# A change to a kernel

A Trainium2 kernel in raw Bass. Each change is traced through the code before it is run; then its result is given, and at the end why.

## The inputs

From the reference program:

~~~python
D_MODEL = 1024
BATCH = 1
SEQ = 512
DEPTH = 1
GRID_W = 64
CTX_LEN = 256
HEAD_DIM = 64
ATTN_Q_HEADS = 8
ATTN_KV_HEADS = 2
ATTN_GROUP = ATTN_Q_HEADS // ATTN_KV_HEADS
WINDOW = 128
ATTN_BLOCK = 128
ROPE_BASE = 10000.0
DN_HEADS = 8
DN_HEAD_DIM = 64
CONV_W = 3
CHUNK = 64
N_DIR = 2
D_FF = 4 * D_MODEL
EPS = 1e-6
NEG_INF = -1e30
ATTN_WIDTH = ATTN_Q_HEADS * HEAD_DIM
KV_WIDTH = ATTN_KV_HEADS * HEAD_DIM
DN_WIDTH = DN_HEADS * DN_HEAD_DIM
IN_SPLITS = (ATTN_WIDTH, KV_WIDTH, KV_WIDTH, DN_WIDTH, DN_WIDTH, DN_WIDTH, DN_WIDTH,
             N_DIR * DN_HEADS, N_DIR * DN_HEADS, D_MODEL, D_MODEL)
IN_WIDTH = 4 * DN_WIDTH + ATTN_WIDTH + 2 * KV_WIDTH + 2 * N_DIR * DN_HEADS + 2 * D_MODEL
DEPTH_2 = 2
POOL_WIDTH = 512
POOL_WINDOWS = (2, 4, 8, 16)
POOL_GROUPS = len(POOL_WINDOWS)
POOL_GC = POOL_WIDTH // POOL_GROUPS
N_HEADS = 4
V_DIM = 2 * HEAD_DIM
QK_WIDTH = N_HEADS * 2 * HEAD_DIM
ATTN_WIDTH_2 = N_HEADS * V_DIM
MIX_WIDTH = POOL_WIDTH + ATTN_WIDTH_2
def setup_inputs(seed=0):
    out = dict(first_inputs(seed))
    for name, value in second_inputs(seed + 1).items():
        if name != "x":
            out[name + "_2"] = value
    return out
def setup_inputs(seed=0):
    import zlib
    import numpy as np
    out = dict(_drawn_inputs(seed))
    spreads = {}
    factors = {'ctx': 3.89,
     'g_norm1': 2.672,
     'q_norm_g': 8.0,
     'k_norm_g': 8.0,
     'attn_sink': 8.0,
     'dn_norm_g': 5.29,
     'g_mix_2': 7.854,
     'g_mlp_2': 4.124,
     'lam_q2_2': 5.594,
     'g_subln_2': 22.165}
    for name, (base, spread) in spreads.items():
        noise = np.random.default_rng([zlib.crc32(name.encode()), seed]).standard_normal(out[name].shape)
        drawn = base * np.exp(spread * noise) if base else spread * noise
        out[name] = __import__('jax').numpy.asarray(drawn.astype(out[name].dtype))
    for name, factor in factors.items():
        out[name] = (out[name] * factor).astype(out[name].dtype)
    return out
~~~

## The kernel

This version passes the check below. Parts that the changes do not touch are left out, as marked.

~~~python
from contextlib import ExitStack
from itertools import cycle
import numpy as np
import concourse.bass as bass
from concourse import mybir
F32 = mybir.dt.float32
F32R = mybir.dt.float32r
BF16 = mybir.dt.bfloat16
ALU = mybir.AluOpType
ACT = mybir.ActivationFunctionType
AXX = mybir.AxisListType.X
P = 128
KT = 8
T = 512
TC = 256
# ... lines 16 to 32 left out
    at, out = 0, {}
# ... lines 34 to 37 left out
class Sig:
    def __init__(self, handle):
        self.handle, self.n, self.at, self.counting = handle, 0, {}, True
    def __call__(self, name=None, by=1):
        self.n += by
        self.at[name] = self.n
        return self.handle, by
    def also(self, name):
        self.at[name] = self.n
# ... lines 47 to 53 left out
class Banks:
    def __init__(self, views, by):
        self.views, self.by, self.at = views, by, {}
        self.restart()
    def restart(self):
        self.n, self.tenant, self.use = 0, [None] * 8, range(8)
    def take(self, name, among=None, width=1):
        among = list(among or self.use)
        b = among[self.n % len(among)]
        self.n += 1
        old = {self.tenant[x] for x in range(b, b + width)} - {None}
        for x in range(b, b + width):
            self.tenant[x] = name
        self.at[name] = b
        return [s[o] for o in sorted(old, key=str) for s in self.by if o in s.at]
# ... lines 69 to 73 left out
def build(nc, I, out):
    ctx = ExitStack()
    with ctx:
# ... lines 77 to 80 left out
        hi, lo = sig("piece_hi"), sig("piece_lo")
        acc = sig("tensor_done")
# ... lines 83 to 92 left out
        hh = sb("hh", [P, 2, KT, T], F32R)
# ... lines 94 to 100 left out
        rs = sb("rs", [P, T])
        sq = sb("sq", [P, 2, T])
        mi = sb("mi", [P, 16])
        REST = 18432
# ... lines 105 to 111 left out
        gg, yy = region([("gg", [P, 2, KT, T], F32R), ("yy", [P, 2, KT, T], F32R)])
        ar2, _, hc2, ctx2 = region([("ar2", [P, REST - 6144], F32), ("gap2", [P, 8], F32),
                                    ("hc2", [P, 2, KT, TC], F32R), ("ctx2", [P, KT, TC], F32)])
        g2, _, gc2 = region([("g2", [P, 2, KT, T], F32R), ("gapc", [P, 8], F32), ("gc2", [P, 2, KT, TC], F32R)])
        psum = [ctx.enter_context(nc.psum_tensor(f"ps{i}", [P, 1024], F32)) for i in range(4)]
        ps = Banks(psum, (act, dve))
# ... lines 118 to 125 left out
        def Q(name):
            a, w = po[name]
            return par1[:, a:a + w]
# ... lines 129 to 133 left out
        def pair(tile, k, sl=slice(None)):
            return tile[:, 0, k, sl], tile[:, 1, k, sl]
        def of(tile, at=0, sl=slice(None)):
            return lambda k: pair(tile, at + k, sl)
        def col(v, k):
            return v[:, k:k + 1]
# ... lines 140 to 156 left out
        def dense(name, src, kt=KT, cols=512, pk=KT, pc=128):
            s = comes(name, src, kt * cols)
            wv = raw[:, s, 0:kt * cols].rearrange("p (k c) -> p k c", k=kt)
            for k in range(0, kt, pk):
                for c in range(0, cols, pc):
                    pieces.append((name, s, wv[:, k:k + pk, c:c + pc], pk, pc))
# ... lines 163 to 175 left out
        for i in range(4):
            dense(f"w1{i}", I["w_1"][i])
# ... lines 178 to 181 left out
        dense("dz", I["w_1"][4])
        let_go("scr2")
        ada1 = hold("ada1")
        dense("mg0", I["w_mg"][0], cols=384)
        let_go("scr")
        for i in range(1, 8):
            dense(f"mg{i}", I["w_mg"][i], cols=384)
        for i in range(2):
            dense(f"out{i}", I["w_out"][i])
        let_go("ada1")
        def mlp_blocks(tag, w1, w2):
            for q in range(4):
                for n, w in (("u", w1), ("d", w2)):
                    for i in range(2):
                        dense(f"{tag}{n}{2 * q + i}", w[2 * q + i])
        tile_piece = {}
        def columns(name, slot, tiles_of):
            wv = raw[:, slot, :].rearrange("p (k c) -> p k c", k=KT)
            for c, tile in tiles_of:
                tile_piece[tile] = len(pieces)
# ... lines 202 to 212 stand in the diff
            c = comes(f"{tag}c", w[2], 4096)
            columns(f"{tag}c", c, [(0, (l, "q", 3)), (1, (l, "u", 2)), (2, (l, "u", 1)), (3, (l, "u", 0))])
        mlp_blocks("m0", I["w_mlp1"], I["w_mlp2"])
        slot2, soft2 = [None, None], [None, None]
        ada_slot = None
        for l in range(2):
            in_blocks(l, I[f"w_in2_{l}"])
            dense(f"o{l}0", I[f"w_out2_{l}"][0])
            let_go(f"att{l}")
            let_go(f"mix{l}")
            dense(f"o{l}1", I[f"w_out2_{l}"][1])
            if l == 0:
                ada_slot = hold("ada_slot")
            mlp_blocks(f"m{l + 1}", I[f"w_m1_{l}"], I[f"w_m2_{l}"])
            if l == 0:
                let_go("ada_slot")
        load_slot = {x[0]: x[1] for x in loads}
        load_before = {x[0]: x[4] for x in loads}
        first = {}
        for n, x in enumerate(pieces):
            first.setdefault(x[0], n)
        final = {x[0]: n for n, x in enumerate(pieces)}
        def w_of(n):
            _, _, _, pk, pc = pieces[n]
            return [ws[:, n % WSN, h, 0:pk * pc].rearrange("p (k c) -> p k c", k=pk) for h in range(2)]
        def sync_x(e, i):
            e.dma_start(xT[:, 4 * i:4 * i + 4, :], I["xT"][:, 4 * i:4 * i + 4, :]).then_inc(*come[f"x{i}"]("in", 16))
        def sync_loads(e):
            sync_x(e, 0)
            for name, k, src, w, before in loads:
# ... lines 243 to 246 left out
                if before in final:
                    e.wait_ge(*lo[final[before]])
                elif before is not None:
                    e.wait_ge(*(dve if before in ("ada1", "mix0", "mix1", "ada_slot") else acc)[before])
                if src is not None:
                    e.dma_start(raw[:, k, 0:w], src).then_inc(*raw_in[k](name, 16))
        done = {"hi": 0, "lo": 0}
        def split_hi(e, upto):
            while done["hi"] <= min(upto, len(pieces) - 1):
                n = done["hi"]
                done["hi"] += 1
                e.wait_ge(*raw_in[pieces[n][1]][pieces[n][0]])
                if n >= WSN:
                    e.wait_ge(*acc["used", n - WSN])
                e.activation(w_of(n)[0], pieces[n][2], ACT.Copy).then_inc(*hi(n))
        def split_lo(e, upto):
            while done["lo"] <= min(upto, len(pieces) - 1):
                n = done["lo"]
                done["lo"] += 1
                e.wait_ge(*hi[n])
                h, l = w_of(n)
                e.tensor_tensor(l, pieces[n][2], h.bitcast(F32), ALU.subtract).then_inc(*lo(n))
# ... lines 269 to 280 left out
        def pe_piece(e, n):
            e.wait_ge(*hi[n])
            e.wait_ge(*lo[n])
            h, l = w_of(n)
            return lambda k: (h[:, k, :], l[:, k, :])
        def pe_tile(e, n, groups, kt=KT, middle=None):
            lhs = pe_piece(e, n)
            for i, (name, rhs, w, ready) in enumerate(groups):
                for t in ps.take(name):
                    e.wait_ge(*t)
                product(e, ps[name][:, 0:w], lhs, rhs, kt, name, ready, middle if i == len(groups) - 1 else None)
            acc.also(("used", n))
        def pe_tiles(e, ns, names, rhs, w, order, ready):
            lhs = [pe_piece(e, n) for n in ns]
            for name in names:
                for t in ps.take(name):
                    e.wait_ge(*t)
            for i, k in order:
                e.wait_ge(*dve[ready, k])
                (lh, ll), (rh, rl) = lhs[i](k), rhs(k)
                o = ps[names[i]][:, 0:w]
                e.matmul(o, lh, rh, start=k == 0, stop=False)
                e.matmul(o, lh, rl, start=False, stop=False)
                m = e.matmul(o, ll, rh, start=False, stop=k == KT - 1)
                if k == KT - 1:
                    m.then_inc(*acc(names[i]))
        by_feature = [(i, k) for k in range(KT) for i in range(2)]
# ... lines 308 to 329 left out
        def dve_silu_c(e, tag, c, u, o, waits):
# ... lines 331 to 333 left out
            e.scalar_tensor_tensor(u, c, 0.0, u, ALU.min, ALU.subtract).then_inc(*dve((tag, "u2")))
# ... lines 335 to 388 left out
        def pe_stat(e, tag, n, bufs, among=None):
            for t in ps.take((tag, "st"), among):
                e.wait_ge(*t)
            e.wait_ge(*dve[tag, "sum", KT - 2])
            e.matmul(ps[tag, "st"][:, 0:n], ones[:, :], bufs[0], start=True, stop=False)
            e.wait_ge(*act[tag, "sq", KT - 1])
            e.matmul(ps[tag, "st"][:, 0:n], ones[:, :], bufs[1], start=False, stop=True).then_inc(*acc((tag, "st")))
        def act_root(e, name, o, src, scale):
            e.activation(o, src, ACT.Ln, scale=scale, bias=eps[0:o.shape[0], :]).then_inc(*act(name))
            e.wait_ge(*act.prev())
            e.activation(o, o, ACT.Exp, scale=-0.5).then_inc(*act((name, "root")))
        def act_rms(e, tag, n, o):
            e.wait_ge(*acc[tag, "st"])
            act_root(e, (tag, "st"), o, ps[tag, "st"][:, 0:n], 1.0 / 1024)
            act.also((tag, "rs"))
# ... lines 404 to 407 left out
        def act_norm(e, tag, bv, dst, bufs, ks=range(KT)):
            for k in ks:
                e.wait_ge(*dve[tag, "y", k])
                e.activation(dst[:, 0, k, :], bufs[k % 4], ACT.Identity, bias=bv(k)).then_inc(*act((tag, "hi", k)))
# ... lines 412 to 417 stand in the diff
            for k in range(KT + 2):
                yield
                if k < KT:
                    if k >= 4:
                        e.wait_ge(*dve[tag, k - 4])
                    e.scalar_tensor_tensor(bufs[k % 4], x[:, k, :], av(k), r, ALU.mult, ALU.mult).then_inc(
                        *dve((tag, "y", k)))
                if k >= 2:
                    e.wait_ge(*act[tag, "hi", k - 2])
                    e.scalar_tensor_tensor(dst[:, 1, k - 2, :], bufs[(k - 2) % 4], bv(k - 2),
                                           dst[:, 0, k - 2, :].bitcast(F32), ALU.add, ALU.subtract).then_inc(
                        *dve((tag, k - 2)))
        def act_head(e, name, dst, src, s, square, waits=()):
# ... lines 431 to 433 left out
            i = e.activation(dst, src, ACT.Copy)
# ... lines 435 to 438 left out
            e.activation(s, src, ACT.Square).then_inc(*act(name))
# ... lines 440 to 466 left out
        A1, A1c, A2, A2c = (mvec[:, 8 * i:8 * i + 8] for i in range(4))
# ... lines 468 to 553 left out
        def dve_first_gain(e, o, i, j):
            e.wait_ge(*dve["mod", i])
            e.scalar_tensor_tensor(o[:, 4 * i - 8:4 * i - 4], mod[:, 4 * i:4 * i + 4, j], 1.0,
                                   Q("gn1")[:, 4 * i - 8:4 * i - 4], ALU.add, ALU.mult).then_inc(*dve(("gain", i, j)))
        def vector_in(e):
            def y(k):
                if k >= 4:
                    e.wait_ge(*dve["x1", k - 4])
                e.scalar_tensor_tensor(bufs_x[k % 4], xT[:, k, :], gain1(k), rs[:, :], ALU.mult, ALU.mult).then_inc(
                    *dve(("x1", "y", k)))
            def low(k):
                e.wait_ge(*act["x1", "hi", k])
                e.scalar_tensor_tensor(hh[:, 1, k, :], bufs_x[k % 4], sh1(0)(k), hh[:, 0, k, :].bitcast(F32), ALU.add,
                                       ALU.subtract).then_inc(*dve(("x1", k)))
# ... lines 568 to 574 left out
            e.wait_ge(*act["x1", "rs"])
# ... lines 576 to 612 left out
        def pe_first_part(e, name, k):
            n, src, w, ready = first_tiles[name]
            if k == 0:
                e.wait_ge(*hi[n])
                e.wait_ge(*lo[n])
# ... lines 618 to 628 left out
        def pe_v_turn(e):
            for name, src, tiles, at in (("vt", "v", 4, 0), ("vtc", "vc", 2, 512)):
                e.wait_ge(*act[src])
# ... lines 632 to 687 left out
        def dve_conv(e, n, m, j, k, dst):
            w, src, c = Q("convw"), ps[n, m, k], dst.shape[1]
# ... lines 690 to 698 left out
        def scalar_qkv(e):
# ... lines 700 to 707 left out
            e.activation(ea, Q("alog")[0:32, :], ACT.Exp).then_inc(*act("ea"))
            for i, (name, x, n) in enumerate(ab_x):
                e.wait_ge(*acc[name])
                e.activation(x, ps[name][0:48, 0:n], ACT.Identity, bias=Q("dtb")[0:48, :]).then_inc(*act(name))
# ... lines 712 to 742 left out
        def vector_qkv(e):
# ... lines 744 to 746 left out
            e.tensor_scalar(qg8, Q("qg"), 0.125, None, ALU.mult).then_inc(*dve("qg8"))
            e.tensor_scalar(Q("convw"), Q("convw"), 0.5, None, ALU.mult).then_inc(*dve("convw"))
            e.wait_ge(*dve["convw"])
            for i, (name, x, n) in enumerate(ab_x):
                s = ab_s[i]
                e.wait_ge(*act[name, "sp"])
                e.scalar_tensor_tensor(x[32:48, :], x[32:48, :], 0.0, s[32:48, :], ALU.min, ALU.subtract).then_inc(
# ... lines 754 to 871 left out
        def pe_flow_part(e, f, k, banks):
            i, g = flows[f]
            n, m, _, _, dst = flow(f)
            if k == 0:
                if g == 0:
                    e.wait_ge(*hi[7 + i])
                    e.wait_ge(*lo[7 + i])
# ... lines 879 to 919 left out
        def act_attention_exp(e, j):
# ... lines 921 to 927 left out
            e.activation(es, Q("sink")[:, h:h + 1], ACT.Exp, bias=nm).then_inc(*act(("a1e", j)))
# ... lines 929 to 978 left out
        def dve_masks(e):
            e.wait_ge(*acc[load_before["att"]])
# ... lines 981 to 983 left out
            e.tensor_scalar(nsink, Q("sink"), -1.0, None, ALU.mult).then_inc(*dve("nsink"))
# ... lines 985 to 1050 left out
        def vector_gates(e):
            e.wait_ge(*acc["gate"])
            e.wait_ge(*dve[("q", 3), "end"])
            e.tensor_copy(rs[:, 0:192], ps_gate()).then_inc(*dve("gate"))
        def vector_decays(e):
# ... lines 1056 to 1058 left out
            e.tensor_tensor(flat(tail), ps_decay(96, 192), flat(Gc), ALU.subtract).then_inc(*dve("decay"))
# ... lines 1060 to 1074 left out
        def pe_tokens(e, i):
            src, srcc, _, n2 = turned[i]
# ... lines 1077 to 1354 left out
        def vector_delta(e):
# ... lines 1356 to 1359 left out
            e.wait_ge(*(lo[final[before]] if before in final else acc[before]))
# ... lines 1361 to 1371 left out
        def dve_step(e, s, step):
            A, V, Xt, IT = tA[s % 2], tV[s % 2], tXt[s % 3], tIT[s % 3]
            latent = s >= 4
            if step == "differences":
                e.wait_ge(*acc["g", s])
                e.tensor_tensor(sD, rowb(Gc, s), head8(("g", s)), ALU.subtract).then_inc(*dve(("g", s)))
# ... lines 1378 to 1381 left out
            elif step == "to queries" and latent:
                e.tensor_tensor(by_way(IT), masks("mincl"), by_way(sD), ALU.subtract).then_inc(*dve(("ITa", s)))
                dve.also(("differences", s))
            elif step == "A":
                e.wait_ge(*act["E", s])
                e.wait_ge(*acc["kk", s])
                kk = keys_by(("kk", s), 0) if latent else by_way(head8(("kk", s)))
                e.tensor_tensor(by_way(A), by_way(A), kk, ALU.mult).then_inc(*dve(("kk", s)))
                e.wait_ge(*dve.prev())
                e.tensor_tensor(A, A, rowb(bet, s), ALU.mult).then_inc(*dve(("A", s)))
            elif step == "qk" and latent:
                e.wait_ge(*act["IT", s])
                e.tensor_tensor(by_way(IT), by_way(IT), keys_by(("kk", s), 1), ALU.mult).then_inc(*dve(("qk", s)))
                dve.also(("kk", s))
            elif step == "first":
# ... lines 1397 to 1401 left out
                e.tensor_tensor(Xt, i64b, Xt, ALU.subtract).then_inc(*dve(("Xt", s, 0)))
# ... lines 1403 to 1406 left out
            elif step[0] == "z":
                l = int(step[1])
                e.wait_ge(*acc["z", s, l])
                e.tensor_tensor(by_parity(Xt), by_parity(Xt), wide8(("z", s, l)), ALU.subtract).then_inc(*dve(("z", s, l)))
                dve.also(("Xt", s, l))
            elif step == "ks":
# ... lines 1413 to 1421 left out
                e.tensor_tensor(sR, sVb, sR, ALU.subtract).then_inc(*dve(("R", s)))
# ... lines 1423 to 1466 left out
        def gpsimd_delta(e):
            before = load_before["scr"]
            e.wait_ge(*(lo[final[before]] if before in final else acc[before]))
# ... lines 1470 to 1506 left out
        def gpsimd_weights(e, t):
            if t > 1:
                e.wait_ge(*dve["modulated1", t - 2])
            e.dma_start(wada1[t % 2], I["w_ada1"][:, t, :]).then_inc(*wada_in[t % 2](("first", t), 16))
        def dve_modulate(e, t):
            e.wait_ge(*wada_in[t % 2]["first", t])
# ... lines 1513 to 1518 left out
        sz, yd = part(10240, 4, T), part(8192, 4, T)
        def tensor_merge(e):
# ... lines 1521 to 1523 left out
            for r in range(4):
                for t in ps.take(("yd", r)):
                    e.wait_ge(*t)
                e.wait_ge(*dve["of"])
# ... lines 1528 to 1531 left out
                m.then_inc(*acc(("yd", r)))
            acc.also("scr")
            ps.use = range(8)
            for mt in range(8):
                n = first[f"mg{mt}"]
                pe_tile(e, n, [(("ga", mt), of(hh), T, None)])
                pe_tile(e, n + 1, [(("gd", mt), of(hh), T, None)])
                pe_pair(e, n + 2, [(("ba", mt), 0, None if mt else "gga"), (("bd", mt), 4, None if mt else "ggd")])
        def pe_pair(e, n, groups):
            lhs = pe_piece(e, n)
            for name, h0, ready in groups:
                for t in ps.take(name):
                    e.wait_ge(*t)
                product(e, ps[name], lambda k: lhs(h0 + k), of(gg, h0), 4, name, ready)
            acc.also(("used", n))
        def scalar_merge(e):
            silu = act_silu_c(e, "silu_c1", cb1, junk1, [come["cb"]["c1"]])
            for _ in range(3):
                next(silu)
            meet(e, act, "delta")
            e.wait_ge(*dve["ssum"])
            act_root(e, "of", ssum, ssum, 1.0 / 64)
            next(silu, None)
            table(e, SET_SIGMOID)
            for m in range(4):
                split_hi(e, first["dz"] + m + 2)
                e.wait_ge(*acc["dz", m])
# ... lines 1559 to 1564 stand in the diff
                split_hi(e, first[f"mg{mt}"] + 4)
                if mt:
                    e.wait_ge(*dve["yy", mt - 1])
                e.wait_ge(*acc["ga", mt])
                e.activation(sq[:, 0, :], ps["ga", mt], ACT.Sigmoid).then_inc(*act(("ga", mt)))
# ... lines 1570 to 1574 left out
        def vector_merge(e):
# ... lines 1576 to 1580 left out
            next(silu)
            e.wait_ge(*act["of", "root"])
            e.tensor_tensor(of_o, of_o, ssum.rearrange("p (x o) -> p x o", o=1).to_broadcast([P, 32, 64]),
                            ALU.mult).then_inc(*dve("of"))
            next(silu, None)
            tiles = iter(range(32))
            for m in range(4):
                split_lo(e, first["dz"] + m + 2)
                e.wait_ge(*act["sz", m])
                e.tensor_tensor(sz[:, m, :], sz[:, m, :], ps["dz", m], ALU.mult).then_inc(*dve(("dz", m)))
# ... lines 1591 to 1604 stand in the diff
                split_lo(e, first[f"mg{mt}"] + 3)
                dve_modulate(e, next(tiles))
                split_lo(e, first[f"mg{mt}"] + 4)
                e.wait_ge(*act["ga", mt])
                e.wait_ge(*acc["ba", mt])
                e.tensor_tensor(sq[:, 0, :], sq[:, 0, :], ps["ba", mt], ALU.mult).then_inc(*dve(("ba", mt)))
                dve_modulate(e, next(tiles))
# ... lines 1612 to 1617 left out
                e.tensor_tensor(yy[:, 1, mt, :], sq[:, 0, :], yy[:, 0, mt, :].bitcast(F32), ALU.subtract).then_inc(
                    *dve(("yy", mt)))
                dve_modulate(e, next(tiles))
            e.wait_ge(*dve.prev())
            dve_gain(e, A2, mod, 4, 0, Q("gn2"))
            dve.also("ada1")
        SQX = [sq[:, i, :] for i in range(2)]
        SQC = [rs[:, 0:TC], rs[:, TC:T]]
# ... lines 1626 to 1629 left out
        def pe_row_stat(e, tag, row):
            j, _, _, _, w, bufs, bank = row
            pe_stat(e, (*tag, j), w, bufs, (bank,))
# ... lines 1633 to 1653 left out
        def modulation(l, at, n, at_weights, share):
# ... lines 1655 to 1673 left out
            def vector(e):
                silu = dve_silu_c(e, tag, cb, u, cb, [come["cb"][l]])
                todo = list(enumerate(jobs))
                for half in range(128):
                    if half in (7, 11):
                        next(silu, None)
                    n_ops = share(half // 2)[half % 2] if half >= 16 else 0
                    for i, (t, j) in todo[:n_ops]:
# ... lines 1682 to 1686 left out
                        if i == len(jobs) - 1:
                            dve.also(("mods", l))
                            if l:
                                dve.also("ada_slot")
# ... lines 1691 to 1695 left out
        def dve_gains2(e, l):
            md = mods[:, 1 + l, :, :]
            e.wait_ge(*dve["mods", l])
            dve_gain(e, A1, md, 1, 0, Q2("gmix", l))
            dve_gain(e, A1c, md, 1, 1, Q2("gmix", l))
            dve_gain(e, A2, md, 4, 0, Q2("gmlp", l))
# ... lines 1702 to 1707 stand in the diff
            by_size = rows_[::-1]
            def tensor(e, ready):
                beside = aside[3](e) if aside and len(aside) > 3 else iter(())
                for j, h, hid, x, w, bufs, bank in by_size:
                    n = start("u", 0)
                    pe_tiles(e, [n, n + 1], [(tag, "u", 0, m, j) for m in range(2)], of(h), w, by_feature, ready[j])
                for m in range(2):
                    acc.also(("used", start("u", 0) + m))
                for q in range(4):
                    for m in range(8):
                        next(beside, None)
                        if m + 8 * q < 2:
                            continue
                        pe_tile(e, start("u", q) + m, [((tag, "u", q, m, j), of(h), w, None)
                                                       for j, h, hid, x, w, bufs, bank in rows_])
                    for m in range(8):
                        next(beside, None)
                        end = q == 3 and m == 7
                        if end and final:
                            hid = rows_[0][2]
                            pe_tile(e, start("d", q) + m, [((tag, "d", q, m, t), of(hid, 0, TOKENS[t]), TC, None)
                                                           for t in range(2)], middle=lambda: pe_end_stat(e, 0))
                            pe_end_stat(e, 1)
                            return
                        pe_tile(e, start("d", q) + m,
                                [((tag, "d", q, m, j), of(hid), w, (tag, "hid", q, j) if m == 0 else None)
                                 for j, h, hid, x, w, bufs, bank in (by_size if end else rows_)],
# ... lines 1735 to 1741 stand in the diff
                for q in range(4):
                    for m in range(8):
                        split_hi(e, start("u", q) + m + 2)
                        for j, h, hid, x, w, bufs, bank in rows_:
                            r = sq[:, (m + j) % 2, 0:w]
                            e.wait_ge(*acc[tag, "u", q, m, j])
                            i = (8 * q + m) * len(rows_) + j
# ... lines 1749 to 1754 left out
                        next(beside, None)
                    for m in range(8):
                        split_hi(e, start("d", q) + m + 2)
                        if final and q == 3:
                            act_end(e, m, split=m == 7)
                        elif q == 3:
# ... lines 1761 to 1766 stand in the diff
                for q in range(4):
                    for m in range(8):
                        split_lo(e, start("u", q) + m + 2)
                        for row in rows_:
                            j, h, hid, x, w, bufs, bank = row
                            r = sq[:, (m + j) % 2, 0:w]
                            i = (8 * q + m) * len(rows_) + j
                            e.wait_ge(*act[tag, "u", q, m, j])
                            e.tensor_tensor(r, r, r, ALU.mult).then_inc(*dve((tag, "r2", i)))
                            if row is rows_[0]:
                                next(beside, None)
                            e.wait_ge(*act[tag, "hid", q, j, m])
                            e.tensor_tensor(hid[:, 1, m, :], r, hid[:, 0, m, :].bitcast(F32), ALU.subtract).then_inc(
                                *dve(((tag, "hid", q, j), m)))
                            dve.also((tag, "r", i))
                        next(beside, None)
                    for m in range(8):
                        split_lo(e, start("d", q) + m + 2)
                        next(beside, None)
                        if final and q == 3 and m == 7:
                            dve_end_residual(e)
                            return
                        for j, h, hid, x, w, bufs, bank in (by_size if q == 3 and m == 7 else rows_):
# ... lines 1790 to 1795 stand in the diff
            def pe_end_stat(e, t):
                for x in ps.take((tag, "st", t), (7,) if t == 0 else None):
                    e.wait_ge(*x)
                o, (total, square) = ps[tag, "st", t][:, 0:TC], SQX
# ... lines 1800 to 1803 left out
            def act_end(e, m, split):
                if not split:
                    e.wait_ge(*dve[tag, "d", 3, m, 0])
                    act_square(e, (tag, "s", 0), m, xT[:, m, :], SQX)
# ... lines 1808 to 1810 left out
                for t in range(2):
# ... lines 1812 to 1814 left out
                    e.activation(SQX[1][:, TOKENS[t]], xT[:, m, TOKENS[t]], ACT.Square).then_inc(*act((tag, "sq7", t)))
                    e.wait_ge(*acc[tag, "st", t])
                    act_root(e, (tag, "st", t), rs[:, TOKENS[t]], ps[tag, "st", t][:, 0:TC], 1.0 / 1024)
# ... lines 1818 to 1833 left out
        bufs_c2 = [ar2[:, 11264 + 256 * i:11520 + 256 * i] for i in range(4)]
        CS, CN = ("c2", "s"), ("c2", "n")
# ... lines 1836 to 1866 left out
        def vector_beside0(e):
            norm = dve_norm_steps(e, CN, ctx2, rs_c2, lambda k: col(A1c, k), shift_c2, hc2, bufs_c2, CS)
            for half, _ in enumerate(mod_l0[2](e)):
# ... lines 1870 to 1881 left out
                if n == 24:
                    e.wait_ge(*act["lam"])
                    e.tensor_tensor(nlam2, lam[:, :, 1:2], lam[:, :, 0:1], ALU.subtract).then_inc(*dve("nlam"))
# ... lines 1885 to 1894 left out
        def gpsimd_mlp0(e):
            e.wait_ge(*acc["out", 7])
            e.dma_start(ctx2[:, :, :], I["ctxT2"]).then_inc(*come["cx2"]("in", 16))
# ... lines 1898 to 1908 left out
        def second(l):
            last = l == 1
            md = mods[:, 1 + l, :, :]
            slot = slot2[l]
            rsc2 = ar2[:, 11008:11264]
# ... lines 1914 to 1926 left out
            xs, cs = (before, "s", 0), (before, "s", 1)
            tx, tc = (l, "nx"), (CN if l == 0 else (l, "nc"))
            shift = lambda j: lambda k: md[:, k, j:j + 1]
            both_streams = lambda name, m: [((l, name, m, j), of((hh, hc2)[j]), (T, TC)[j], None)
                                            for j in streams_of(name)]
            jobs = [(kind, qb, t4) for t4 in range(4) for kind in range(1 if last else 2) for qb in range(2 if kind else 4)]
# ... lines 1933 to 1936 left out
            streams_of = lambda name: range(2 if name == "k" or not last else 1)
            flows = [(name, m, j) for name, m in (("k", 2), ("q", 2), ("k", 3), ("q", 3), ("u", 2), ("u", 1), ("u", 0))
                     for j in streams_of(name)]
            out_rows = [(0, hh, None, xT, T, SQX, 7)] + ([] if last else [(1, hc2, None, ctx2, TC, SQC, 6)])
# ... lines 1941 to 1959 stand in the diff
                e.wait_ge(*acc[xs, "st"])
                e.dma_start(rope, I["rope2"]).then_inc(*come["rope"](l, 16))
                e.dma_start(wpl, I["w_pool"][l]).then_inc(*come["wpl"](l, 16))
            def rope_dst(name, m):
                return kall[:, m, 256:768] if name == "k" else q2[:, m, :]
            def ctx_dst(name, m):
                return kall[:, m, 0:256] if name == "k" else qc[:, m, :]
            ahead = [("k", 0), ("q", 0), ("k", 1), ("q", 1)]
            U = [3, 2, 1, 0]
            def pe_turn(e, name, m):
# ... lines 1970 to 2012 stand in the diff
                pe_tile(e, tile_piece[l, "q", 1], both_streams("q", 1))
                pe_turn(e, "k", 1)
            def pe_pool(e, m, j, bank=None):
                w = (T, TC)[j]
                e.wait_ge(*dve[l, "y", m, j])
                for t in ps.take((l, "wp", m, j), bank):
# ... lines 2019 to 2021 left out
            def act_keep(e, name, m, j):
                e.wait_ge(*acc[l, name, m, j])
                e.activation(ctx_dst(name, m) if j else rope_dst(name, m), ps[l, name, m, j][:, 0:(T, TC)[j]],
                             ACT.Identity, scale=0.125 if name == "q" else 1.0).then_inc(*act((l, name, m, j)))
            def act_up(e, m, j):
                w = (T, TC)[j]
                e.wait_ge(*acc[l, "u", m, j])
                e.wait_ge(*pool[l, "zero"])
# ... lines 2030 to 2051 stand in the diff
            def pool_up(m, j):
                return (mixp, mixpc)[j][:, m, :]
            def pool_two(j):
                if j:
                    return ar2[:, 11840:12128], soft[:, 3072:3360]
# ... lines 2057 to 2060 left out
            def gpsimd_in2(e):
                e.wait_ge(*lo[final[load_before[f"mix{l}"]]])
# ... lines 2063 to 2065 left out
            def dve_pool_sums(e, m, j):
                cur, L = pool_up(m, j), (T, TC)[j] + 32
                e.wait_ge(*act[l, "u", m, j])
                if m != U[0]:
                    e.wait_ge(*acc[l, "wp", U[U.index(m) - 1], j])
                elif j:
                    e.wait_ge(*lo[final[load_before[f"att{l}"]]])
                else:
                    e.wait_ge(*act[tc, "hi", KT - 1])
                for i in range(m + 1):
                    L -= 1 << i
                    if i:
                        e.wait_ge(*dve.prev())
                    two = pool_two(j)[i % 2]
                    e.tensor_tensor(two[:, 0:L], cur[:, 0:L], cur[:, 1 << i:(1 << i) + L], ALU.add).then_inc(
                        *dve((l, "sums", m, j)))
                    cur = two
            def dve_pool_mean(e, m, j):
                w, win, y = (T, TC)[j], 2 << m, pooled(m, j)
                ed = C("edge").rearrange("p (g e) -> p g e", g=4)
                e.wait_ge(*dve[l, "sums", m, j])
                e.tensor_scalar(y, y, 1.0 / win, None, ALU.mult).then_inc(*dve())
                e.wait_ge(*dve.prev())
                e.tensor_tensor(y[:, 0:8], y[:, 0:8], ed[:, m, 0:8], ALU.mult).then_inc(*dve())
                e.tensor_tensor(y[:, w - 8:w], y[:, w - 8:w], ed[:, m, 8:16], ALU.mult).then_inc(*dve())
                e.wait_ge(*dve.prev())
                e.tensor_tensor(y, y, pool_up(m, j)[:, 16:16 + w], ALU.subtract).then_inc(*dve((l, "y", m, j)))
# ... lines 2093 to 2097 left out
            def dve_turn_sin(e, name, m):
                e.wait_ge(*acc[(l, name, m, 0), "pm"])
                e.wait_ge(*dve.prev())
                e.tensor_tensor(rs[:, :], ps[(l, name, m, 0), "pm"], rope[:, 1, :], ALU.mult).then_inc(
                    *dve(((l, name, m, 0), "pm")))
            def dve_turn_cos(e, name, m):
                x = rope_dst(name, m)
                e.tensor_tensor(x, x, rope[:, 0, :], ALU.mult).then_inc(*dve())
# ... lines 2106 to 2123 stand in the diff
                dve_turn_sin(e, "k", 1)
                dve_turn_cos(e, "k", 1)
                split_lo(e, tile_piece[l, "q", 1] + 3)
            def cols_of(i):
                return TC if jobs[i][0] else 768
# ... lines 2129 to 2227 left out
            def pe_flow_part2(e, f, k):
                name, m, j = flows[f]
                n = tile_piece[l, name, m]
                if k == 0:
                    if j == 0:
                        e.wait_ge(*hi[n])
                        e.wait_ge(*lo[n])
# ... lines 2235 to 2268 left out
            def pe_out_tiles(e, order):
                n = first[f"o{l}0"]
                names = [(l, "out", m, 0) for m in range(2)]
                for i, k in order:
                    if k == OK[0]:
                        e.wait_ge(*hi[n + i])
                        e.wait_ge(*lo[n + i])
# ... lines 2276 to 2358 left out
            def mixed(m, j):
                src = head_out2(m - 4, j) if m >= 4 else pool_up(m, j)[:, 0:(T, TC)[j]]
                return (hc2 if j else hh), src
            def act_mix(e, m, j):
                dst, src = mixed(m, j)
# ... lines 2364 to 2366 left out
                e.activation(dst[:, 0, m, :], src, ACT.Copy).then_inc(*act((l, "mix", m, j)))
            def scalar_attention2(e):
                e.wait_ge(*lo[final[load_before[f"att{l}"]]])
# ... lines 2370 to 2422 left out
            def dve_mix(e, m, j):
                dst, src = mixed(m, j)
                e.wait_ge(*act[l, "mix", m, j])
                e.tensor_tensor(dst[:, 1, m, :], src, dst[:, 0, m, :].bitcast(F32), ALU.subtract).then_inc(
# ... lines 2427 to 2473 left out
            def vector_out2(e):
                split_lo(e, first[f"o{l}0"] + 1)
                meet(e, dve, (l, "attention"))
                for m in range(8):
                    split_lo(e, first[f"o{l}0"] + m + 2)
# ... lines 2479 to 2482 left out
            gains = lambda k: col(A2, k), lambda k: col(A2c, k)
            r_out = rs[:, :], rsc2
            def tensor_mlp(e):
                ps.use = range(8)
                up_down[0](e, [(l, "mx", 0), (l, "mx", 1)])
            def scalar_mlp(e):
                norm_c = lambda ks: act_norm(e, (l, "mx", 1), shift2(md, 1), hc2, bufs_m[1], ks)
                if not last:
                    act_rms(e, (l, "so", 1), TC, rsc2)
                    norm_c(range(0, 3))
                act_rms(e, (l, "so", 0), T, rs[:, :])
                if not last:
                    norm_c(range(3, KT))
                act_norm(e, (l, "mx", 0), shift2(md, 0), hh, bufs_m[0])
                up_down[1](e, (l, "mx", 0))
            def vector_mlp(e):
                for j, h, hid, x, w, bufs, bank in out_rows[::-1]:
                    dve_norm(e, (l, "mx", j), x, r_out[j], gains[j], shift2(md, j), h, bufs_m[j], (l, "so", j))
                up_down[2](e)
# ... lines 2502 to 2508 stand in the diff
                    [vector_head, vector_in2, vector_attention2, vector_out2, vector_mlp],
                    [gpsimd_head, gpsimd_in2, gpsimd_mlp])
        second_block = [second(0), second(1)]
        res = ar2[:, 8192:12288].rearrange("p (t k n) -> p t k n", t=2, k=KT)
        def vector_final(e):
            e.wait_ge(*act["m2", "gained", 6])
            for t in range(2):
                e.wait_ge(*act[("m2", "st", t), "root"])
                r = rs[:, TOKENS[t]]
# ... lines 2518 to 2524 left out
        def sync_out(e):
            for t in range(2):
                for k0, k1, last in ((0, 4, 0), (4, 8, 7)):
                    e.wait_ge(*dve["scaled", t, last])
# ... lines 2529 to 2637 left out
def kernel(**inputs):
# ... lines 2639 to 2654 left out
    aq, ak, av, dq, dk, dv, dz, da, db, ga, gd = (w[:, a:b] for a, b in zip(cut[:-1], cut[1:]))
# ... lines 2656 to 2668 left out
    def rows(v, at=0):
# ... lines 2670 to 2709 left out
~~~

## The check

Each version is built for the chip and then run in the instruction-level simulator with its race detector on. The run must end, and the outputs must be finite and agree with the reference within bounds. A version can fail by a data race, a semaphore race, a deadlock, NaN or inf, wrong values, a read of memory that it has not written, or a refusal by the build. The simulator fills memory that was never written with NaN and refuses most reads of bytes that still belong to an earlier tile.

## Change 1, to the kernel above

~~~diff
--- before.py
+++ after.py
@@ -202,11 +202,10 @@
                 pieces.append((name, slot, wv[:, :, c * 128:c * 128 + 128], KT, 128))
         def in_blocks(l, w):
             tag = f"in{l}"
+            dense(f"{tag}v", w[3], pk=2, pc=512)
             a = comes(f"{tag}a", w[0], 4096)
-            columns(f"{tag}a", a, [(0, (l, "u", 3)), (1, (l, "k", 0)), (2, (l, "q", 0))])
+            columns(f"{tag}a", a, [(0, (l, "u", 3)), (1, (l, "k", 0)), (2, (l, "q", 0)), (3, (l, "k", 1))])
             slot2[l] = hold(f"mix{l}")
-            dense(f"{tag}v", w[3], pk=2, pc=512)
-            columns(f"{tag}a", a, [(3, (l, "k", 1))])
             b = comes(f"{tag}b", w[1], 4096)
             columns(f"{tag}b", b, [(0, (l, "q", 1)), (1, (l, "k", 2)), (2, (l, "q", 2)), (3, (l, "k", 3))])
             soft2[l] = hold(f"att{l}")
@@ -412,6 +411,8 @@
         def dve_norm(e, *args):
             for _ in dve_norm_steps(e, *args):
                 pass
+        def dve_norm_steps_of(*args):
+            return [lambda e: dve_norm_steps(e, *args)]
         def dve_norm_steps(e, tag, x, r, av, bv, dst, bufs, stats=None):
             e.wait_ge(*act[stats or tag, "rs"])
             e.wait_ge(*dve.prev())
@@ -1559,6 +1560,8 @@
                 e.activation(sz[:, m, :], ps["dz", m], ACT.Sigmoid).then_inc(*act(("sz", m)))
                 e.activation(gg[:, 0, m, :], ya[:, m, :], ACT.Copy).then_inc(*act(("gga", m)))
             for r in range(4):
+                if r < 2:
+                    split_hi(e, first["mg0"] + 2 + r)
                 e.wait_ge(*dve["yd", r])
                 e.activation(gg[:, 0, 4 + r, :], yd[:, r, :], ACT.Copy).then_inc(*act(("ggd", r)))
             for mt in range(8):
@@ -1591,14 +1594,19 @@
                 e.wait_ge(*act["gga", m])
                 e.tensor_tensor(gg[:, 1, m, :], ya[:, m, :], gg[:, 0, m, :].bitcast(F32), ALU.subtract).then_inc(
                     *dve(("gga", m)))
-            for r in range(4):
-                e.wait_ge(*acc["yd", r])
-                e.wait_ge(*dve["dz", r])
-                e.scalar_tensor_tensor(yd[:, r, :], ps["yd", r], Q("dng"), sz[:, r, :], ALU.mult, ALU.mult).then_inc(
-                    *dve(("yd", r)))
-                e.wait_ge(*act["ggd", r])
-                e.tensor_tensor(gg[:, 1, 4 + r, :], yd[:, r, :], gg[:, 0, 4 + r, :].bitcast(F32),
-                                ALU.subtract).then_inc(*dve(("ggd", r)))
+            for r in range(5):
+                if r < 4:
+                    e.wait_ge(*acc["yd", r])
+                    e.wait_ge(*dve["dz", r])
+                    e.scalar_tensor_tensor(yd[:, r, :], ps["yd", r], Q("dng"), sz[:, r, :], ALU.mult,
+                                           ALU.mult).then_inc(*dve(("yd", r)))
+                if r:
+                    e.wait_ge(*act["ggd", r - 1])
+                    e.tensor_tensor(gg[:, 1, 3 + r, :], yd[:, r - 1, :], gg[:, 0, 3 + r, :].bitcast(F32),
+                                    ALU.subtract).then_inc(*dve(("ggd", r - 1)))
+                if r == 2:
+                    split_lo(e, first["mg0"] + 2)
+            split_lo(e, first["mg0"] + 3)
             for mt in range(8):
                 split_lo(e, first[f"mg{mt}"] + 2)
                 dve_modulate(e, next(tiles))
@@ -1702,6 +1710,7 @@
             if l == 0:
                 dve_gain(e, A2c, md, 4, 1, Q2("gmlp", l))
         TOKENS = (slice(0, TC), slice(TC, T))
+        begin_context = [None, None]
         def mlp_streams(tag, md, rows_, aside=None, final=False):
             def start(way, q):
                 return first[f"{tag}{way}{2 * q}"]
@@ -1735,7 +1744,6 @@
                                 middle=(lambda: pe_row_stat(e, (tag, "s"), rows_[1])) if end and len(rows_) > 1 else None)
                         if q == 2 and m == 7:
                             ps.use = range(8 - len(rows_))
-                pe_row_stat(e, (tag, "s"), rows_[0])
             def scalar(e, norm):
                 e.wait_ge(*dve[norm, KT - 1])
                 beside = aside[1](e) if aside else iter(())
@@ -1761,6 +1769,8 @@
                             for j, h, hid, x, w, bufs, bank in (by_size if m == 7 else rows_):
                                 e.wait_ge(*dve[tag, "d", q, m, j])
                                 act_square(e, (tag, "s", j), m, x[:, m, 0:w], bufs)
+                                if m == 7 and j:
+                                    begin_context[1][0](e)
                         next(beside, None)
             def vector(e):
                 beside = aside[2](e) if aside else iter(())
@@ -1790,6 +1800,8 @@
                             if q:
                                 e.wait_ge(*dve[tag, "d", q - 1, m, j])
                             dve_residual(e, (tag, "d", q, m, j), x, m, w, gate_col(md, 5, m, j))
+                            if q == 3 and m == 7 and j:
+                                begin_context[1][1](e)
                             if q == 3 and 0 < m < KT - 1:
                                 dve_square_sum(e, (tag, "s", j), m, bufs)
                         next(beside, None)
@@ -1941,19 +1953,27 @@
             bufs_m = mod_bufs(T, ar2[:, 9216:10240]), [ar2[:, 256 * i:256 * i + 256] for i in range(4)]
             rows_ = [(0, hh, g2, xT, T, SQX, 7)] + ([] if last else [(1, hc2, gc2, ctx2, TC, SQC, 6)])
             up_down = mlp_streams(f"m{l + 1}", md, rows_, None if last else mod_l1, last)
+            def act_begin_context(e):
+                act_rms(e, cs, TC, rsc2)
+                act_norm(e, tc, shift(1), hc2, bufs_c2, range(0, 3))
+            norm_context = dve_norm_steps_of(tc, ctx2, rsc2, lambda k: col(A1c, k), shift(1), hc2, bufs_c2, cs)
+            def dve_begin_context(e):
+                norm_context[1:] = [norm_context[0](e)]
+                for _ in range(5):
+                    next(norm_context[1])
+            if l:
+                begin_context[l] = act_begin_context, dve_begin_context
             def scalar_head(e):
-                split_hi(e, tile_piece[l, "u", 3] + 2)
-                if l:
-                    act_rms(e, cs, TC, rsc2)
-                    act_norm(e, tc, shift(1), hc2, bufs_c2, range(0, 3))
-                act_rms(e, xs, T, rs[:, :])
+                split_hi(e, first[f"in{l}v"] + 2)
                 if l:
                     act_norm(e, tc, shift(1), hc2, bufs_c2, range(3, KT))
+                act_rms(e, xs, T, rs[:, :])
                 act_norm(e, tx, shift(0), hh, bufs_x2)
             def vector_head(e):
-                split_lo(e, tile_piece[l, "u", 3] + 2)
+                split_lo(e, first[f"in{l}v"] + 2)
                 if l:
-                    dve_norm(e, tc, ctx2, rsc2, lambda k: col(A1c, k), shift(1), hc2, bufs_c2, cs)
+                    for _ in norm_context[1]:
+                        pass
                 dve_norm(e, tx, xT, rs[:, :], lambda k: col(A1, k), shift(0), hh, bufs_x2, xs)
             def gpsimd_head(e):
                 e.wait_ge(*dve["mods", l])
@@ -1970,43 +1990,42 @@
                 if (name, m) == ("k", 0):
                     e.wait_ge(*come["cst2"]["in"])
                 pe_head_turn(e, (l, name, m, 0), T, rope_dst(name, m), "perm2", act[l, name, m, 0])
+            def pe_values(e, kh, tokens):
+                h, lw = w_of(first[f"in{l}v"] + kh)
+                e.wait_ge(*hi[first[f"in{l}v"] + kh])
+                e.wait_ge(*lo[first[f"in{l}v"] + kh])
+                for i in tokens:
+                    if kh == 0:
+                        for t in ps.take((l, "v", i), (i,)):
+                            e.wait_ge(*t)
+                    src, at = (hc2, i * 128) if i < 2 else (hh, (i - 2) * 128)
+                    for k in (2 * kh, 2 * kh + 1):
+                        e.wait_ge(*dve[tc if i < 2 else tx, k])
+                        xh, xl = pair(src, k, slice(at, at + 128))
+                        for a, b in ((xh, h), (xh, lw), (xl, h)):
+                            mm = e.matmul(ps[l, "v", i], a, b[:, k % 2, :], start=k == 0 and a is xh and b is h,
+                                          stop=k == 7 and a is xl)
+                    if kh == 3:
+                        mm.then_inc(*acc((l, "v", i)))
+                if kh == 3:
+                    acc.also(("used", first[f"in{l}v"] + kh))
+                elif 5 in tokens:
+                    mm.then_inc(*acc(("used", first[f"in{l}v"] + kh)))
             def tensor_in2(e):
+                pe_values(e, 0, (0, 1))
+                pe_stat(e, xs, T, SQX, (7,))
+                pe_values(e, 1, (0, 1))
+                pe_values(e, 2, (0, 1))
+                for kh in range(3):
+                    pe_values(e, kh, range(2, 6))
+                pe_values(e, 3, range(6))
                 ps.use = range(8)
-                n = tile_piece[l, "u", 3]
-                cn = [(i, (l, name, m, 1)) for i, (name, m) in enumerate((("u", 3), ("k", 0), ("q", 0)))
-                      if name == "k" or not last]
-                pe_tiles(e, [n + i for i, _ in cn], [name for _, name in cn], of(hc2), TC,
-                         [(i, k) for k in range(KT) for i in range(len(cn))], tc)
-                pe_tiles(e, [n, n + 1], [(l, "u", 3, 0), (l, "k", 0, 0)], of(hh), T, by_feature, tx)
-                for i in range(2):
-                    acc.also(("used", n + i))
-                pe_tiles(e, [n + 2], [(l, "q", 0, 0)], of(hh), T, [(0, k) for k in range(KT)], tx)
-                acc.also(("used", n + 2))
+                pe_tile(e, tile_piece[l, "u", 3], both_streams("u", 3))
+                pe_tile(e, tile_piece[l, "k", 0], both_streams("k", 0))
+                pe_tile(e, tile_piece[l, "q", 0], both_streams("q", 0))
                 pe_turn(e, "k", 0)
-                n = first[f"in{l}v"]
-                for kh in range(4):
-                    h, lw = w_of(n + kh)
-                    e.wait_ge(*hi[n + kh])
-                    e.wait_ge(*lo[n + kh])
-                    for i in range(6):
-                        if kh == 0:
-                            for t in ps.take((l, "v", i)):
-                                e.wait_ge(*t)
-                        src, at = (hc2, i * 128) if i < 2 else (hh, (i - 2) * 128)
-                        for kk in range(2):
-                            k = 2 * kh + kk
-                            xh, xl = pair(src, k, slice(at, at + 128))
-                            for a, b in ((xh, h), (xh, lw), (xl, h)):
-                                mm = e.matmul(ps[l, "v", i], a, b[:, kk, :], start=k == 0 and a is xh and b is h,
-                                              stop=k == 7 and a is xl)
-                        if kh == 3:
-                            mm.then_inc(*acc((l, "v", i)))
-                    if kh < 3:
-                        mm.then_inc(*acc(("used", n + kh)))
-                    else:
-                        acc.also(("used", n + kh))
+                pe_tile(e, tile_piece[l, "k", 1], both_streams("k", 1))
                 pe_turn(e, "q", 0)
-                pe_tile(e, tile_piece[l, "k", 1], both_streams("k", 1))
                 e.wait_ge(*come["wpl"][l])
                 for j in streams_of("u"):
                     pe_pool(e, 3, j)
@@ -2030,22 +2049,15 @@
                 e.activation(pool_up(m, j)[:, 16:16 + w], ps[l, "u", m, j][:, 0:w], ACT.Copy).then_inc(
                     *act((l, "u", m, j)))
             def scalar_in2(e):
-                n = tile_piece[l, "u", 3]
-                if not last:
-                    act_up(e, 3, 1)
-                act_keep(e, "k", 0, 1)
-                if not last:
-                    act_keep(e, "q", 0, 1)
-                act_up(e, 3, 0)
-                act_keep(e, "k", 0, 0)
-                split_hi(e, n + 4)
-                act_keep(e, "q", 0, 0)
-                split_hi(e, n + 7)
+                split_hi(e, tile_piece[l, "k", 0])
                 for i in range(6):
                     e.wait_ge(*acc[l, "v", i])
                     e.activation(vall[:, i, :], ps[l, "v", i], ACT.Copy).then_inc(*act((l, "v", i)))
-                for name, m in ahead[2:]:
-                    split_hi(e, tile_piece[l, name, m] + 2)
+                split_hi(e, tile_piece[l, "q", 0])
+                for j in streams_of("u"):
+                    act_up(e, 3, j)
+                for name, m in ahead:
+                    split_hi(e, tile_piece[l, name, m] + (2 if (name, m) != ("q", 0) else 1))
                     for j in streams_of(name):
                         act_keep(e, name, m, j)
                 split_hi(e, tile_piece[l, "q", 1] + 3)
@@ -2106,18 +2118,17 @@
                 e.wait_ge(*dve.prev())
                 e.tensor_tensor(x, x, rs[:, :], ALU.add).then_inc(*dve(((l, name, m, 0), "end")))
             def vector_in2(e):
-                n = tile_piece[l, "u", 3]
-                split_lo(e, n + 4)
+                split_lo(e, tile_piece[l, "q", 0])
+                for j in streams_of("u"):
+                    dve_pool_sums(e, 3, j)
+                    dve_pool_mean(e, 3, j)
+                    split_lo(e, tile_piece[l, "q", 0] + 1)
                 e.wait_ge(*come["rope"][l])
                 dve_turn_sin(e, "k", 0)
                 dve_turn_cos(e, "k", 0)
-                split_lo(e, n + 7)
+                split_lo(e, tile_piece[l, "k", 1] + 1)
                 dve_turn_sin(e, "q", 0)
                 dve_turn_cos(e, "q", 0)
-                for j in streams_of("u"):
-                    dve_pool_sums(e, 3, j)
-                    dve_pool_mean(e, 3, j)
-                split_lo(e, tile_piece[l, "k", 1] + 2)
                 for j in streams_of("u"):
                     dve_pool_out(e, 3, j)
                 split_lo(e, tile_piece[l, "q", 1] + 2)
@@ -2502,7 +2513,7 @@
             def gpsimd_mlp(e):
                 meet(e, pool, (l, "attention"))
                 if l == 0:
-                    e.wait_ge(*acc[load_before["ada_slot"]])
+                    e.wait_ge(*dve[load_before["ada_slot"]])
                     mod_l1[0](e)
             return ([tensor_in2, tensor_attention2, tensor_out2, tensor_mlp],
                     [scalar_head, scalar_in2, scalar_attention2, scalar_out2, scalar_mlp],
~~~

### Trace

**1. The diff, hunk by hunk.**
- `in_blocks`: piece order becomes v0..v3, u3, k0, q0, k1. Load and hold order becomes v, a, mix, b, att, c.
- `dve_norm_steps_of`: returns a one-element list that makes the generator.
- `scalar_merge`: pieces mg0+2 and mg0+3 are split inside the `yd` loop.
- `vector_merge`: the `ggd` subtraction lags one trip, with two `split_lo` calls added.
- `begin_context` and `mlp_streams`: the trailing stat of `rows_[0]` goes. ACT and DVE start the context norm at q=3, m=7, j=1.
- `second`: `act_begin_context` and `dve_begin_context` use `rsc2`, `bufs_c2`, `hc2`. The heads are shortened.
- `pe_values` and `tensor_in2`: values go to banks 0..5, stat `xs` to bank 7, then tiles u3, k0, q0, k1.
- `scalar_in2` and `vector_in2`: reordered.
- `gpsimd_mlp`: the wait moves from `acc` to `dve`.

**2. Raw slots.** Does the semaphore in `gpsimd_mlp` match the new holder? The body of `comes` and `hold` is left out. Cyclic allocation over three slots, skipping held ones, explains the old code: a0, mix1, v2, b0, att2, c0, o0 0, o1 1, ada 2. There `ada_slot` follows att0, which is waited on `acc`. The new order gives v0, a1, mix2, b0, att1, c0, o0 0, o1 1 (after att0), ada 2 (after mix0). `sync_loads` uses `dve` for "mix0" and `acc` for "att0", so the changed wait agrees. For l=1, m1 alternates slots 0 and 1, then v takes 2 (after `ada_slot`), a 0, mix 1, b 2, att 0. The predecessors of mix and att are pieces, so `lo[final[load_before[...]]]` resolves. Before the change in1a already followed `ada_slot`, so the m1 lookahead meets the same release.

**3. Merge hunk.** The dz loop ends with `split_hi(first["dz"] + 5)`, which is mg0+1. `WSN` is left out; three is the tight case. Then mg0+2 needs `used` of dz3, and mg0+3, split at r=1, needs `used` of mg0. PE reaches ga0 after the four yd products. Can DVE block it? DVE does yd0, yd1, ggd0, yd2, then waits for `act["ggd", 1]`, which follows ACT's wait. PE's ga0 therefore may not need yd3's eviction. It would only if `ps.take(("ga", 0))` landed on yd3's bank, and the bank counter before this point comes from left-out lines. The printed lines show no cycle; this remains a possible risk. The subtraction writes row 3+r = 4+(r-1) from yd[r-1], for r=1..4, under names ggd0..ggd3. DVE's `split_lo(mg0+2)` needs the hi issued at r=0, and mg0+3 comes after the loop. No row is lost.

**4. Context norm inside m1: progress.** At m=7 the order is j=1, then j=0. PE finishes the j=1 product and runs the context stat as `middle` of the j=0 product. That stat needs `sum` 6 (DVE, m=6) and `sq` 7 (ACT, just issued). ACT then passes `acc[cs, "st"]` and writes `rsc2`. DVE calls `next` five times: the first waits for `rs`, the second gives y0, the third y1, the fourth y2 and lo0, the fifth y3 and lo1. ACT's `range(0, 3)` needs y0..y2, and lo0 and lo1 need hi0 and hi1. Both engines proceed to j=0 with no cycle. The head resumes with y4 and lo2, and ACT with hi3..hi7. The generator is remade by each `dve_begin_context` call, so a repeated tracing pass does not find it exhausted.

**5. Context norm: overwritten bytes.** Laid over one region, g2 covers 0..8192 and gc2 covers 8200..12296, overlapping `rsc2` (11008..11264) and `bufs_c2` (11264..12288). Could the j=0 product still read gc2? It reads g2 only. The last gc2 reads precede the context stat on PE, and the Trainium skill's TensorE page says matmuls complete in program order. `acc[cs, "st"]` thus orders the writes. `hc2` was last read by the u products, whose counts ACT had already waited for. `rs` holds SQC, and it is rewritten by `act_rms(xs)` only after the context stat. ACT writes in Ln/Exp/Identity, as the old head did without a `table` call.

**6. Context gains.** `col(A1c, k)` must already hold layer 1's gain. The old `vector_head` used A1c without computing it, so it was made earlier, but the place of the `dve_gains2` call is left out. The jobs must finish before v0's split at m=6, since v's load waits for `ada_slot`; a gain issued right after them precedes the new reads. The generator starts with `e.wait_ge(*dve.prev())`, covering every earlier DVE op. The residual of ctx2 row 7 is covered too. Nothing printed places the gain after m=7.

**7. `pe_values`.** The m1 lookahead at m=6 and m=7 splits v0 and v1; the heads split v2. PE does kh 0 on tokens 0 and 1 with tc 0 and 1, which the early norm supplied. It then runs the `xs` stat, kh 1 and kh 2 on tokens 0 and 1, kh 0..2 on tokens 2..5, and kh 3 on all. Three pieces stay live, so three ws slots suffice. `used` v0, v1, v2 are given when `5 in tokens`, and v3's is the last value count through `acc.also`. No matmul gets two increments.
Is an accumulation group broken by another? `start` holds only at k=0, first product, and each token has its own bank 0..5. The stat is in bank 7. The PSUM page limits a `first_mm` clear to its own bank, so partial sums survive. `take` waits for the old tenants' DVE or ACT counts. DVE's j=0 residual needs nothing from the values, so that wait ends.

**8. Stat moved.** The name `xs` equals the tuple the removed `pe_row_stat` formed, for tag `before`. ACT finishes context hi3..hi7 first and then waits for `acc[xs, "st"]`. Those need DVE y4..y7, and no `rs`. PE needs only v0, tc 1 and the old tenants' counts of banks 0 and 1 before the stat. `gpsimd_head` still waits for a count that follows all d products.

**9. Splits in `in2`.** With `WSN` three, `split_hi(k0)` needs `used` v0, v1, v2. The value copies need lo v3, which DVE does before waiting for hi q0. hi q0 needs `used` v3; hi k1 needs `used` u3, after both `act_up`. DVE does pool sums for j=0, then `split_lo(q0+1)`, which is k1. For j=1 it waits `lo[final[load_before["att0"]]]`, and att0 follows in0a, whose final piece is k1. The lo was issued one line before, so this closes; for l=1 the loop's single trip still splits k1. q1's lo needs hi from the k1 trip of `ahead`, needing only q0's keep. PE's turn of q0 needs lo k1, already given.

**10. Pool sums moved earlier.** May they overwrite norm buffers still in use? `act[l, "u", 3, j]` follows the u3 product, after values that waited for `dve[tc, 7]` and `dve[tx, 7]`. Those follow the ACT and DVE reads of the buffers. The turns still wait for their PE products and for `rope`, and `rs` is reused after `dve.prev()`.

**11. Weighing.** No printed line gives a race, cycle or unwritten read. The riskiest new access is the write of `rsc2` and `bufs_c2` over gc2 while PE still works on m1, closed by `e.wait_ge(*acc[tag, "st"])` in `act_rms`. Residual risk lies in ga0's bank at r=1 and the unseen place of the layer 1 gains. The forecast is a pass.

Verdict before the run: it passes the check (chance of passing: 80 in 100).

### Result

The version passed the check. It also gave the right result on a Trainium2 chip.

## Why change 1 passed

A near version deadlocked:

~~~text
DeadlockException: Deadlock detected!
simulate(): machine quiescent with 10 timeline(s) still parked — deadlock:
  Core 0: PE waits for ACT, ACT waits for PE.
  Core 0: PE is stuck at I-9104 (EventSemaphore, just before kernel.py:2006): scalar_done (Sem103) is 518 and must be >= 519. ACT I-24055 (Activation, kernel.py:2056) would add 1, but comes 5 instructions after I-24047, where ACT is stuck; 609 more instructions would add to it.
  Core 0: ACT is stuck at I-24047 (Activation, kernel.py:260): tensor_done (Sem102) is 516 and must be >= 517. PE I-9111 (Matmult, kernel.py:2006) would add 1, but comes 6 instructions after I-9104, where PE is stuck; 513 more instructions would add to it.
[cut]
~~~

From that version to this one:

~~~diff
--- before.py
+++ after.py
@@ -1997,5 +1997,5 @@
                 for i in tokens:
                     if kh == 0:
-                        for t in ps.take((l, "v", i)):
+                        for t in ps.take((l, "v", i), (i,)):
                             e.wait_ge(*t)
                     src, at = (hc2, i * 128) if i < 2 else (hh, (i - 2) * 128)
@@ -2013,5 +2013,4 @@
                     mm.then_inc(*acc(("used", first[f"in{l}v"] + kh)))
             def tensor_in2(e):
-                ps.use = range(6)
                 pe_values(e, 0, (0, 1))
                 pe_stat(e, xs, T, SQX, (7,))
~~~

The most breakable place is the bank choice in `pe_values`. All six value groups stay open until `kh == 3`, so no two tokens may share a bank. The line `ps.take((l, "v", i), (i,))` ensures this by giving token i bank i, whatever the shared counter holds.

The near version had `ps.use = range(6)` and `ps.take((l, "v", i))`. `take` picks `among[self.n % len(among)]` and adds 1 on every call. The `pe_stat` call on `(7,)` between tokens 0, 1 and tokens 2 to 5 therefore uses up a count. Token 0 gets offset 0 and token 5 gets offset 6, which is 0 modulo 6: the same bank.

The message fits. PE stands before a value matmul, wanting `scalar_done` 519, which the value copy I-24055 would give, likely that of token 0. ACT stands at I-24047 in `split_hi`, likely piece v3. It wants `tensor_done` 517 from I-9111, likely the `used` count of v0, which token 5 gives at `kh == 0`. The copy comes behind that split, and its own product would finish only at `kh == 3`. The deciding rule comes from the code of `Banks.take`.

The trace in hindsight. The forecast was right. Step 7 decided it with "each token has its own bank 0..5", but it did not quote `(i,)` or count the stat's step of `self.n`, the place where the near version broke. 

The three-deep weight ring assumed in steps 3, 7 and 9 fits the message, if I-24047 is piece v3 waiting for v0. Step 2 guessed the slot order from left-out bodies, and step 6 guessed where the layer 1 gains are made. The pass settles both doubts for this build, and also the doubt about the bank of ga0 in step 3.

To carry over. When several accumulation groups stay open while another `take` runs between their own, step the shared bank counter through every call, including calls pinned to another bank, and check that no open group's bank comes up again.
